# A change to a kernel

A Trainium2 kernel in raw Bass. Each change is traced through the code before it is run; then its result is given, and at the end why.

## The inputs

From the reference program:

~~~python
D_MODEL = 1024
BATCH = 1
SEQ = 512
DEPTH = 1
N_META = 16
BLOCK = 128
META_PAD = BLOCK - N_META
RET_HEADS = 4
RET_DK = D_MODEL // 8
RET_DV = D_MODEL // 4
DIFF_HEADS = 8
DIFF_HD = D_MODEL // 16
DIFF_VD = 2 * DIFF_HD
CONV_WIDTH = D_MODEL
CONV_K = 3
N_BRANCH = 3
BRANCH_W = D_MODEL
D_FF = 4 * D_MODEL
EPS = 1e-6
NEG_INF = -1e30
IN_WIDTHS = (RET_HEADS * RET_DK, RET_HEADS * RET_DK, RET_HEADS * RET_DV, RET_HEADS * RET_DV,
             2 * DIFF_HEADS * DIFF_HD, 2 * DIFF_HEADS * DIFF_HD, DIFF_HEADS * DIFF_VD,
             CONV_WIDTH, CONV_WIDTH, CONV_WIDTH, N_BRANCH * D_MODEL)
D_IN = sum(IN_WIDTHS)
GRID_W = 64
CTX_LEN = 256
N_HEADS_NA = 8
HEAD_DIM_NA = 64
WIN_H = 8
WIN_W = 16
NA_QCOLS = 16
NA_KCOLS = 32
N_HEADS_MLA = 8
MLA_Q_RANK = 768
MLA_KV_RANK = 256
MLA_NOPE_DIM = 64
MLA_ROPE_DIM = 32
MLA_V_DIM = 64
D_FF_2 = 2816
ROPE_BASE = 10000.0
RMS_EPS = 1e-6
ATTN_QBLOCK = 128
N_MOD = 9
HALF_STEP = 0.5
NA_WIDTH = N_HEADS_NA * HEAD_DIM_NA
def setup_inputs(seed=0):
    out = dict(first_inputs(seed))
    for name, value in second_inputs(seed + 1).items():
        if name != "x":
            out[name + "_2"] = value
    return out
def setup_inputs(seed=0):
    import zlib
    import numpy as np
    out = dict(_drawn_inputs(seed))
    spreads = {}
    factors = {'diff_subln_w': 7.076,
     'norm2_w': 3.551,
     'final_norm_w': 2.859,
     'norm_g_2': 5.271,
     'b_gate_2': 5.153,
     'g_q_lora_2': 8.0,
     'g_kv_lora_2': 8.0,
     'rpb_2': 8.0}
    for name, (base, spread) in spreads.items():
        noise = np.random.default_rng([zlib.crc32(name.encode()), seed]).standard_normal(out[name].shape)
        drawn = base * np.exp(spread * noise) if base else spread * noise
        out[name] = jnp.asarray(drawn.astype(out[name].dtype))
    for name, factor in factors.items():
        out[name] = (out[name] * factor).astype(out[name].dtype)
    return out
~~~

## The kernel

This version passes the check below. Parts that the changes do not touch are left out, as marked.

~~~python
import math
from contextlib import ExitStack
import numpy as np
import concourse.bass as bass
from concourse import mybir
F32 = mybir.dt.float32
F32R = mybir.dt.float32r
ALU = mybir.AluOpType
ACT = mybir.ActivationFunctionType
AX = mybir.AxisListType.X
P = 128
D = 1024
KC = D // P
SEQ = 512
META = 16
T1 = META + SEQ
# ... lines 17 to 21 left out
TILES = [(0, META)] + [(META + P * t, P) for t in range(NT)]
RET_H, RET_DK, RET_DV = 4, P, 2 * P
DIFF_H = 8
W_RQ, W_RK, W_RV, W_RG = 0, 512, 1024, 2048
# ... lines 26 to 29 left out
GRID_W, GRID_H = 64, 8
# ... lines 31 to 37 left out
NA_START = [8 * min(max(16 * t - 8, 0), 32) for t in range(NT)]
# ... lines 39 to 42 left out
    at = 0
# ... lines 44 to 49 left out
def shape_constants():
# ... lines 51 to 59 left out
    put("slope8", 8.0 * 2.0 ** -(np.arange(DIFF_H) + 1.0)[None, :])
# ... lines 61 to 63 left out
    for t in (0, 1, 3):
        ws = np.clip(16 * t + b - 8, 0, GRID_W - 16)
        kc = NA_START[t] // GRID_H + a
        kinds.append(np.where((kc >= ws) & (kc < ws + 16), 0.0, NEG))
# ... lines 68 to 86 left out
class Count:
    def __init__(self, base, *terms):
        self.base, self.terms = base, terms
    def __add__(self, n):
        return Count(self.base + n, *self.terms)
    @property
    def slot(self):
        return self.base % 2
    def value(self, add=0):
        v = self.base + add
        for reg, step in self.terms:
            v = reg * step + v
# ... lines 99 to 104 stand in the diff
def val(count):
    return count.value() if isinstance(count, Count) else count
def alone(eng, passed):
    eng.sem_inc(passed, 1)
U_RET = 0
U_BR = [RET_H * 6, RET_H * 6 + 16 + DIFF_H * 3, RET_H * 6 + 32 + DIFF_H * 3 + KC * 3]
U_DIFF = U_BR[0] + 16
# ... lines 112 to 122 left out
G1 = [(0, T1 // 2), (T1 // 2, T1 // 2)]
# ... lines 124 to 126 left out
def build(nc, I, out):
    with ExitStack() as ctx:
# ... lines 129 to 133 left out
        def at(name, off, shape, dt=F32):
            return nc.alloc_sbuf_tensor_at(name, [P] + list(shape), dt, offset=base0 + off)
        top = [0]
        def seq(name, shape, dt=F32):
# ... lines 138 to 154 left out
        PH = top[0]
        def cst(name, lo=0, hi=P):
            a, n = _C[name]
            return const[lo:hi, a:a + n]
# ... lines 159 to 162 left out
        ACT_B = KC * T1 * 4
        X = at("x1", PH, [KC, T1])
        HH = at("h_hi", PH + ACT_B, [KC, T1], F32R)
        HL = at("h_lo", PH + 2 * ACT_B, [KC, T1], F32R)
# ... lines 167 to 169 left out
        SCR = PH + 6 * ACT_B
        tmp = [at(f"tmp{s}", SCR + s * 4 * T1, [T1]) for s in range(2)]
        sqb = [at(f"square{s}", SCR + (2 + s) * 4 * T1, [T1]) for s in range(2)]
        ssq = at("ssq", SCR + 4 * 4 * T1, [T1])
        rstd = at("rstd", SCR + 5 * 4 * T1, [T1])
        S1 = SCR + 6 * 4 * T1
# ... lines 176 to 185 left out
        rY = at("ret_y", o, [5, RET_DV]); o += 4 * 5 * RET_DV
        bst = at("bn_stats", o, [5, 6]); o += 128
        bag = at("bn_aggr", o, [5, 2]); o += 64
        rvar = at("ret_var", o, [5]); o += 32
# ... lines 190 to 197 stand in the diff
        dT = [at(f"diff_pT{s}", o + s * 4 * 5 * P, [5, P]) for s in range(2)]; o += 8 * 5 * P
        dV = at("diff_v", o, [5, P]); o += 20 * P
        dO = at("diff_o", o, [5, P]); o += 20 * P
        dOn = at("diff_on", o, [5, P]); o += 20 * P
# ... lines 202 to 285 left out
        G = [ps(f"unit_acc{s}", 1024) for s in range(2)]
# ... lines 287 to 289 left out
        lo_split = sem("lo_split")
        unit_done = sem("unit_done")
        evicted = [sem(f"evicted{s}") for s in range(2)]
# ... lines 293 to 317 left out
        br_lo = sem("branch_ready")
        mg_add = sem("merged_added"); mg_hi = sem("merged_hi_done")
        d_bias = sem("diff_bias_ready"); d_qk = sem("diff_qk"); d_log = sem("diff_logits"); d_exp = sem("diff_exp")
        d_att = sem("diff_att"); d_tr = sem("diff_tr"); d_at = sem("diff_at"); d_pv = sem("diff_pv")
        d_o = sem("diff_o_out"); d_vt = sem("diff_vt"); d_v = sem("diff_v_ready"); d_ss = sem("diff_ss_ready")
        d_pow = sem("diff_pow"); d_on = sem("diff_on_ready"); d_ot = sem("diff_ot"); d_hi = sem("diff_hi")
# ... lines 324 to 341 left out
        def two(ap, n):
            return ap.rearrange("p (s n) -> p s n", s=2)
        def acc(t, geo, rows=P, lo=0):
            n = geo[0][1]
            if len(geo) == 1:
                return t[lo:rows, 0:n]
            return t[:, :].rearrange("p (s n) -> p s n", s=2)[lo:rows, :, 0:n]
# ... lines 349 to 353 left out
        def landed(eng, v):
            eng.wait_ge(raw_landed[v.slot], val(Count(16 * (v.base // 2) + 16, *((r, 8 * st) for r, st in v.terms))))
# ... lines 356 to 360 left out
        def _(sp):
# ... lines 362 to 376 left out
            def load(u, src, kc, n):
                if u.terms or u.base >= 2:
                    sp.wait_ge(lo_split, val(u + (-1)))
                if u.terms:
                    alone(sp, sp_passed)
                sp.dma_start(raw[u.slot][:, 0:kc, 0:n], src.rearrange("(k p) n -> p k n", p=P)).then_inc(
# ... lines 383 to 394 left out
            def ret_cols(h, k):
                c, step = ((W_RQ, P), (W_RK, P), (W_RV, 256), (W_RV + P, 256), (W_RG, 256), (W_RG + P, 256))[k]
# ... lines 397 to 440 left out
            def load_swiglu(base, w1, w3, w2):
                with sp.Fori(0, 2) as part:
                    with sp.Fori(0, 8) as n:
                        for e, w in enumerate((w1, w3)):
                            load(Count(base + e, (part, 24), (n, 2)), cols(w, part * D + n * P), KC, P)
                    with sp.Fori(0, 4) as i:
                        for e in range(2):
                            load(Count(base + 16 + e, (part, 24), (i, 2)),
                                 I[w2][0, bass.ds(part * D, D), bass.ds(i * 256 + e * P, P)], KC, P)
                with sp.Fori(0, 6) as n:
                    for e, w in enumerate((w1, w3)):
                        load(Count(base + 48 + e, (n, 2)), cols(w, n * P + 2 * D), KC, P)
                with sp.Fori(0, 4) as i:
                    for e in range(2):
                        load(Count(base + 60 + e, (i, 2)),
# ... lines 456 to 463 left out
            with sp.Fori(0, 2) as i:
                for e in range(2):
                    for k, c in enumerate((W_QA, W_KA, W_VA)):
# ... lines 467 to 487 left out
                sp.dma_start(grid[16 * t:16 * t + 16, :, :], orow[t % 2][:, :]).then_inc(o_st[t % 2], 16)
            for s in range(2):
                sp.wait_ge(o_st[s], 32)
        @block.tensor
# ... lines 492 to 509 stand in the diff
                pe.wait_ge(nrm_add, NSQ[norms[0]])
                for j, (a, m) in enumerate(geo):
                    last = pe.matmul(A[0][:, 512 * j:512 * j + m], ones, src[:, a:a + m], start=True, stop=True)
                last.then_inc(nrm_sum, 1)
# ... lines 514 to 520 left out
            for c in range(KC):
                if c >= 2:
                    pe.wait_ge(xT_out, val(c - 1))
                for t, (q0, n) in enumerate(TILES):
                    dst = A[c % 2][:, 512:512 + n] if t == 0 else A[c % 2][:, P * (t - 1):P * t]
                    last = tr(dst, xt[t][0:n, P * c:P * (c + 1)], n)
                last.then_inc(xT_done, 1)
            sum_squares(ssq, G1)
            def retention(h):
                u = Count(U_RET, (h, 6))
                for k in range(3):
                    unit(u + k, HH, HL, G1, ready=(ap_lo, 0) if k == 0 else None)
                for s in range(2):
                    pe.wait_ge(evicted[s], val(u.turns() + 2))
                for c, (q0, n) in enumerate(TILES):
# ... lines 536 to 543 left out
                unit(u + 3, HH, HL, G1)
                for s in range(2):
                    pe.wait_ge(evicted[s], val(u.turns() + 3))
                pe.wait_ge(r_st, val(Count(5, (h, 5))))
                for half in range(2):
                    for t, (q0, n) in reversed(list(enumerate(TILES))):
                        a = (t - 1) * RET_DV + half * P
                        dst = A[1][0:n, half * P:half * P + P] if t == 0 else A[0][:, a:a + P]
                        last = tr(dst, rvT[half][:, q0:q0 + n])
                last.then_inc(r_vt, 1)
                unit(u + 4, HH, HL, G1)
                pe.wait_ge(r_v, val(Count(1, (h, 1))))
                for t, (q0, n) in reversed(list(enumerate(TILES))):
                    dst = A[1][0:n, 0:RET_DV] if t == 0 else A[0][:, (t - 1) * RET_DV:t * RET_DV]
                    for c in range(t, -1, -1):
                        k0, kn = TILES[c]
                        a = ST_AT[c] + q0 - k0
                        last = pe.matmul(dst, rST[0:kn, a:a + n], rV[0:kn, c, :], start=(c == t), stop=(c == 0))
                last.then_inc(r_pv, 1)
                unit(u + 5, HH, HL, G1)
                pe.wait_ge(r_y, val(Count(1, (h, 1))))
                for half in range(2):
                    for t, (q0, n) in reversed(list(enumerate(TILES))):
# ... lines 567 to 570 left out
                retention(h)
            def merge(r):
                with pe.Fori(0, KC) as n:
                    u = Count(U_BR[r], (n, 2))
# ... lines 575 to 585 stand in the diff
                    for m in range(2):
                        r = slice(64 * m, 64 * m + 64)
                        last = pe.matmul(A[0][0:n, 512 * m:512 * m + min(w, 512)], dq[r, q0:q0 + n],
                                         dk[r, 0:min(w, 512)], start=True, stop=True)
                    if w > 512:
                        for m in range(2):
                            r = slice(64 * m, 64 * m + 64)
                            last = pe.matmul(A[1][0:n, 512 * m:512 * m + w - 512], dq[r, q0:q0 + n],
                                             dk[r, 512:w], start=True, stop=True)
# ... lines 595 to 603 stand in the diff
                    for c in range(t, 0, -1):
                        tr(A[1][:, 512 + P * (c - 1):512 + P * (c - 1) + n],
                           p[0:n, TILES[c][0]:TILES[c][0] + P], n)
# ... lines 607 to 615 stand in the diff
                        kn = TILES[c][1]
# ... lines 617 to 657 stand in the diff
                    unit(Count(U_CONV + k, (i, 6)), HH, HL, G1)
            merge(2)
            def ada_unit(a):
                pe.wait_ge(ada_landed[a.slot], val(Count(16 * (a.base // 2) + 16, *((r, 8 * st) for r, st in a.terms))))
                dst = A[1][:, bass.ds(a.value() * 2 + 512, 2)]
                for k in range(KC):
                    last = pe.matmul(dst, araw[a.slot][:, k, :], silu_c[:, k, :], start=(k == 0), stop=(k == KC - 1))
                last.then_inc(ada_used, 1)
            pe.wait_ge(cols_act, 1)
            for n in range(KC):
                unit(Count(U_OUT + n), MH, ML, G1, ready=(m_lo, 0))
                ada_unit(Count(n))
            sum_squares(ssq, G1)
            with pe.Fori(0, FF1 // D) as part:
                with pe.Fori(0, 4) as i:
                    for e in range(2):
                        unit(Count(U_FF + e, (part, 16), (i, 2)), HH, HL, G1, ready=(ap_lo, KC))
                        ada_unit(Count(8 + e, (part, 16), (i, 2)))
                with pe.Fori(0, 4) as i:
                    for e in range(2):
                        u = Count(U_FF + 8 + e, (part, 16), (i, 2))
                        pe.wait_ge(ff_lo, val(Count(8, (part, 8))))
                        unit(u, BH, BL, G1)
                        ada_unit(Count(16 + e, (part, 16), (i, 2)))
            sum_squares(ssq, G1)
# ... lines 683 to 692 left out
            def swiglu(base, geo, ap0, f0):
                with pe.Fori(0, 2) as part:
                    with pe.Fori(0, 8) as n:
                        for e in range(2):
                            unit(Count(base + e, (part, 24), (n, 2)), H2H, H2L, geo,
                                 ready=(ap_lo, ap0) if e == 0 else None)
                    with pe.Fori(0, 4) as i:
                        for e in range(2):
                            pe.wait_ge(ff_lo, val(Count(f0 + 8, (part, 8))))
                            unit(Count(base + 16 + e, (part, 24), (i, 2)), UH2, UL2, geo)
# ... lines 703 to 712 left out
            def na_pair(p, u):
                for k in range(3):
                    unit(u + k, H2H, H2L, GL if k == 0 else G2, ready=(ap_lo, 3 * KC) if k == 0 else None)
                for k in range(3):
                    pe.wait_ge(evicted[(u + k).slot], val((u + k).turns() + 2))
# ... lines 718 to 728 left out
                def qk(s):
                    e, t = divmod(s, NT)
                    if s >= 2:
                        pe.wait_ge(n_exp, val(at_(s - 1)))
                    r = slice(64 * e, 64 * e + 64)
                    a = CTX + NA_START[t]
                    q = nq[r, P * t:P * t + P]
                    b = 512 * (s % 2)
                    pe.matmul(A[0][:, b:b + 256], q, nk[r, a:a + 256], start=True, stop=True)
                    pe.matmul(A[0][:, b + 256:b + 512], q, nk[r, 0:CTX], start=True, stop=True).then_inc(n_qk, 1)
# ... lines 739 to 785 left out
            def mla_head(h):
                u = Count(U_MLA, (h, 2))
                unit(u, CQH, CQL, GS, kc=6, n=QK)
                pe.wait_ge(evicted[u.slot], val(u.turns() + 2))
                pe.matmul(A[1][0:QK, 0:SEQ], cst("rot", 0, QK), mq[0:QK, :], start=True, stop=True).then_inc(k_rot, 1)
                unit(u + 1, CKH, CKL, G2, kc=2)
                pe.wait_ge(evicted[(u + 1).slot], val((u + 1).turns() + 2))
# ... lines 793 to 797 left out
                def qk(t):
                    if t:
                        pe.wait_ge(k_exp, val(Count(t, (h, 4))))
                    for a, m in ((0, 512), (512, T2 - 512)):
                        last = pe.matmul(A[0][:, a:a + m], mq[0:QK, P * t:P * t + P], mk[0:QK, a:a + m],
                                         start=True, stop=True)
                    last.then_inc(k_qk, 1)
# ... lines 805 to 866 left out
        def _(act):
            for s in range(2):
                act.sem_inc(evicted[s], 1)
            def split(v):
                act.drain()
                landed(act, v)
                if v.terms or v.base >= 2:
                    act.wait_ge(unit_done, val(v + (-1)))
                act.activation(wh[v.slot][:, :, :], raw[v.slot][:, :, :], ACT.Copy).then_inc(hi_split, 1)
            def done(u):
                act.drain()
                act.wait_ge(unit_done, val(u + 1))
# ... lines 879 to 884 left out
            def root(dst, geo, features):
# ... lines 886 to 890 left out
                act.activation(like(dst[:, n0:n1], geo), acc(A[0], geo), ACT.Sqrt, bias=eps_col,
                               scale=1.0 / features).then_inc(nrm_root, 1)
            def hi_part(dst, src):
                nap[0] += 1
                act.wait_ge(ap_tmp, nap[0])
                act.activation(dst, src, ACT.Copy).then_inc(ap_hi, 1)
# ... lines 897 to 906 left out
            root(rstd, G1, D)
            for c in range(KC):
                hi_part(HH[:, c, :], tmp[c % 2][:, :])
            with act.Fori(0, RET_H) as h:
                u = Count(U_RET, (h, 6))
                for k, dst in enumerate((rq, rk, rvT[0], rvT[1])):
                    done(u + k)
                    act.activation(two(dst[:, :], T1 // 2), acc(G[k % 2], G1), ACT.Copy).then_inc(evicted[k % 2], 1)
                    split(u + k + 2)
                act.wait_ge(r_vt, val(Count(1, (h, 1))))
                act.activation(rV[:, 1:5, :], A[0][:, :].rearrange("p (t n) -> p t n", t=4), ACT.Copy)
                act.activation(rV[0:META, 0, :], A[1][0:META, 0:RET_DV], ACT.Copy).then_inc(r_v, 1)
                for k in (4, 5):
                    done(u + k)
                    act.activation(two(rg[k - 4][:, :], T1 // 2), acc(G[k % 2], G1), ACT.Silu).then_inc(
                        evicted[k % 2], 1)
                    split(u + k + 2)
                for half in range(2):
                    act.wait_ge(r_tmp, val(Count(half + 1, (h, 2))))
                    act.activation(BH[:, bass.ds(h * 2 + half, 1), :], tmp[half][:, :].unsqueeze(1),
                                   ACT.Copy).then_inc(r_hi, 1)
            def merge(r):
                with act.Fori(0, KC) as n:
                    u = Count(U_BR[r], (n, 2))
                    done(u)
                    act.wait_ge(evicted[(u + -1).slot], val((u + -1).turns() + 2))
                    act.activation(two(sg[0][:, :], T1 // 2), acc(G[u.slot], G1), ACT.Sigmoid).then_inc(
                        evicted[u.slot], 1)
                    split(u + 2)
                    split(u + 3)
                    if r == 2:
# ... lines 938 to 946 stand in the diff
                    act.wait_ge(d_log, val(cnt(5 - t)))
                    for m in range(2):
                        p = dL[t % 2][m][0:n, 0:q0 + n]
                        last = act.activation(p, p, ACT.Exp, bias=dnb[0:n, t % 2, m:m + 1], scale=0.125,
                                              accum_out=dsum[0:n, t % 2, m:m + 1])
                    last.then_inc(d_exp, 1)
                def copy_pT(t):
                    q0, n = TILES[t]
                    act.drain()
                    act.wait_ge(d_tr, val(cnt(5 - t)))
                    last = act.activation(dT[t % 2][0:META, 0, 0:n], meta_pT(t, n), ACT.Copy)
                    if t:
                        last = act.activation(dT[t % 2][:, 1:t + 1, :],
                                              A[1][:, 512:512 + P * t].rearrange("p (c n) -> p c n", n=P), ACT.Copy)
                    last.then_inc(d_at, 1)
                def out_o(t):
                    q0, n = TILES[t]
                    act.drain()
                    act.wait_ge(d_pv, val(cnt(5 - t)))
                    act.activation(dO[0:n, t, :], A[1][0:n, 256:384], ACT.Copy)
                    act.activation(dsq[0:n, :], A[1][0:n, 256:384], ACT.Square,
                                   accum_out=dss[0:n, t:t + 1]).then_inc(d_o, 1)
                head = i * 2 + e
# ... lines 970 to 989 stand in the diff
                copy_pT(3)
                exps(1)
# ... lines 992 to 1011 stand in the diff
                    u = Count(U_CONV + 3 * e, (i, 6))
                    for k, dst in enumerate((cb, cc)):
                        s = (u + k).slot
                        done(u + k)
                        act.activation(two(dst[:, :], T1 // 2), acc(G[s], G1), ACT.Copy).then_inc(evicted[s], 1)
# ... lines 1017 to 1019 left out
                    act.activation(BH[:, bass.ds(i * 2 + e, 1), :], cy[:, :].unsqueeze(1), ACT.Copy).then_inc(c_hi, 1)
            merge(2)
            for n in range(KC):
                u = Count(U_OUT + n)
                split(u + 2)
                act.wait_ge(evicted[u.slot], val(u.turns() + 2))
                square(X[:, n, :], sqb, T1)
            root(rstd, G1, D)
            for c in range(KC):
                hi_part(HH[:, c, :], tmp[c % 2][:, :])
            with act.Fori(0, FF1 // D) as part:
                with act.Fori(0, 4) as i:
                    for e in range(2):
                        u = Count(U_FF + e, (part, 16), (i, 2))
                        done(u)
                        act.activation(two(sqb[0][:, :], T1 // 2), acc(G[u.slot], G1), ACT.Relu).then_inc(ff_r, 1)
                        split(u + 2)
                        act.wait_ge(evicted[u.slot], val(u.turns() + 2))
                        act.activation(BH[:, bass.ds(i * 2 + e, 1), :], sqb[1][:, :].unsqueeze(1),
                                       ACT.Copy).then_inc(ff_hi, 1)
                with act.Fori(0, 4) as i:
                    for e in range(2):
                        split(Count(U_FF + 10 + e, (part, 16), (i, 2)))
            for s in range(2):
                u = Count(U_FA - 2 + s)
                act.wait_ge(evicted[u.slot], val(u.turns() + 2))
# ... lines 1046 to 1048 left out
            root(rstd, G1, D)
            def squares2(src, n0, ready):
                act.drain()
                act.wait_ge(ap_lo, nap[0])
                for c in range(KC):
                    ready(c)
# ... lines 1055 to 1072 left out
            def swiglu(base, geo, n0, f0, final):
                g0 = geo[0][0]
                def up(u, n):
                    done(u)
                    act.activation(like(tm2[0][:, n0:T2], geo), acc(G[u.slot], geo), ACT.Silu).then_inc(
# ... lines 1078 to 1080 left out
                    act.wait_ge(evicted[(u + 1).slot], val((u + 1).turns() + 2))
                    act.activation(UH2[:, bass.ds(n, 1), n0:T2], tm2[1][:, n0:T2].unsqueeze(1),
                                   ACT.Copy).then_inc(ff_hi, 1)
# ... lines 1084 to 1096 left out
                for u in last_two:
                    act.wait_ge(evicted[u.slot], val(u.turns() + 2))
# ... lines 1099 to 1104 left out
            with act.Fori(0, 2) as i:
                for p in range(2):
                    u = Count(U_NA + 3 * p, (i, 6))
                    for k, (dst, geo) in enumerate(((nq, GL), (nk, G2), (nvT, G2))):
                        s = (u + k).slot
                        done(u + k)
                        act.activation(like(dst[:, :], geo), acc(G[s], geo), ACT.Copy).then_inc(evicted[s], 1)
# ... lines 1112 to 1120 left out
            for c in range(4):
                act.wait_ge(n_ot, c + 1)
                act.activation(NA_OH[:, c, :], A[c % 2][:, 0:SEQ], ACT.Copy).then_inc(n_hi, 1)
# ... lines 1124 to 1126 left out
            for k in range(2):
                u = Count(U_LORA + k)
                done(u)
                act.activation(two(ckvT[:, k, :], T2 // 2), acc(G[u.slot], G2), ACT.Copy).then_inc(evicted[u.slot], 1)
# ... lines 1131 to 1135 left out
            act.activation(two(mkr[:, :], T2 // 2)[0:QK], acc(G[u.slot], G2, QK), ACT.Copy).then_inc(evicted[u.slot], 1)
# ... lines 1137 to 1141 left out
            for k in range(6):
                u = Count(U_LORA + 3 + k)
                done(u)
                act.activation(cqT[:, k, :], acc(G[u.slot], GS), ACT.Copy).then_inc(evicted[u.slot], 1)
# ... lines 1146 to 1152 left out
            with act.Fori(0, 8) as h:
                u = Count(U_MLA, (h, 2))
                done(u)
                act.activation(mq[0:QK, :], acc(G[u.slot], GS, QK), ACT.Copy).then_inc(evicted[u.slot], 1)
# ... lines 1157 to 1160 left out
                act.activation(two(mvT[:, :], T2 // 2)[NOPE:P], acc(G[s], G2, P, NOPE), ACT.Copy).then_inc(evicted[s], 1)
                split(u + 3)
                def exps(t):
                    b = t % 2
                    act.drain()
                    act.wait_ge(k_log, val(Count(t + 1, (h, 4))))
                    act.activation(mP[b][:, :], A[0][:, 0:T2], ACT.Exp, bias=mst[:, b, 1:2], scale=QK ** -0.5,
                                   accum_out=mst[:, b, 2:3]).then_inc(k_exp, 1)
                exps(0)
                for t in range(NT):
# ... lines 1171 to 1174 left out
                    act.activation(mT[b][:, 0:4, :], A[1][:, 0:512].rearrange("p (c n) -> p c n", n=P),
                                   ACT.Copy).then_inc(k_at, 1)
            for c in range(4):
                act.wait_ge(k_ot, c + 1)
                act.activation(ML_OH[:, c, :], A[c % 2][:, 0:SEQ], ACT.Copy).then_inc(k_hi, 1)
            with act.Fori(0, KC) as n:
# ... lines 1181 to 1189 left out
                act.activation(MH2[:, bass.ds(n, 1), :], tm2[0][:, 0:SEQ].unsqueeze(1), ACT.Copy).then_inc(mg_hi, 1)
            with act.Fori(0, 4) as i:
                for e in range(2):
                    u = Count(U_OUT2 + e, (i, 2))
                    done(u)
                    act.activation(Y2[:, bass.ds(i * 2 + e, 1), CTX:T2], acc(G[u.slot], GS).unsqueeze(1),
                                   ACT.Copy).then_inc(evicted[u.slot], 1)
# ... lines 1197 to 1207 left out
        def _(pool):
# ... lines 1209 to 1212 left out
            with pool.Fori(0, DIFF_H) as h:
                pool.wait_ge(d_ss, val(Count(1, (h, 1))))
                pool.tensor_tensor(dpow[:, :], dss2[:, :], minus_half[:, 0:5], ALU.pow).then_inc(d_pow, 1)
# ... lines 1216 to 1229 left out
        def _(dve):
            def split(v):
                dve.wait_ge(hi_split, val(v + 1))
                s = v.slot
                dve.tensor_tensor(wl[s][:, :, :], raw[s][:, :, :], wh[s][:, :, :].bitcast(F32),
                                  ALU.subtract).then_inc(lo_split, 1)
            def done(u):
                dve.drain()
                dve.wait_ge(unit_done, val(u + 1))
            nsq, nroot, nap = [0], [0], [0]
            def add_square(dst, buf, n, first):
# ... lines 1241 to 1244 left out
                if first:
                    dve.tensor_copy(dst, b).then_inc(nrm_add, 1)
                else:
                    dve.tensor_tensor(dst, dst, b, ALU.add).then_inc(nrm_add, 1)
# ... lines 1249 to 1254 left out
            def scaled(chunks, bufs, hi, lo, scale):
                n0 = nap[0]
                def low(c):
                    dve.wait_ge(ap_hi, n0 + c + 1)
                    dve.tensor_tensor(lo(c), bufs(c), hi(c).bitcast(F32), ALU.subtract).then_inc(ap_lo, 1)
# ... lines 1260 to 1296 left out
            with dve.Fori(0, RET_H) as h:
# ... lines 1298 to 1312 left out
                for t, (q0, n) in enumerate(TILES):
                    dve.bn_stats(bst[0:n, t, :], head_psum(t, n))
                dve.drain()
                for t, (q0, n) in enumerate(TILES):
# ... lines 1317 to 1321 left out
                for t, (q0, n) in enumerate(TILES):
# ... lines 1323 to 1333 left out
                for half in range(2):
                    dve.wait_ge(r_hi, val(Count(half + 1, (h, 2))))
                    dve.tensor_tensor(BL[:, bass.ds(h * 2 + half, 1), :], tmp[half][:, :].unsqueeze(1),
                                      BH[:, bass.ds(h * 2 + half, 1), :].bitcast(F32), ALU.subtract).then_inc(br_lo, 1)
                dve.drain()
            def merge(r):
                with dve.Fori(0, KC) as n:
                    u = Count(U_BR[r], (n, 2))
                    split(u + 2)
                    done(u + 1)
                    s = (u + 1).slot
                    g = two(sg[0][:, :], T1 // 2)
                    mg = MG[:, bass.ds(n, 1), :]
                    if r == 0:
                        dve.tensor_tensor(mg.rearrange("p a (s n) -> p (a s) n", s=2), acc(G[s], G1), g,
                                          ALU.mult).then_inc(evicted[s], 1)
                    else:
                        dve.tensor_tensor(two(tmp[0][:, :], T1 // 2), acc(G[s], G1), g, ALU.mult).then_inc(evicted[s], 1)
# ... lines 1352 to 1355 left out
                    split(u + 3)
                    if r == 2:
                        dve.drain()
                        dve.wait_ge(mg_hi, val(Count(1, (n, 1))))
# ... lines 1360 to 1368 stand in the diff
                    r0 = T1 - P - q0
# ... lines 1370 to 1376 stand in the diff
                        dve.tensor_tensor_reduce(dL[b][m][0:n, 0:w1], A[0][0:n, 512 * m:512 * m + w1],
                                                 dR[0:n, r0:r0 + w1], 1.0, 3 * NEG * 1e7, ALU.add, ALU.max,
                                                 dmax[0:n, 0, m:m + 1])
                    if w > 512:
                        dve.drain()
                        for m in range(2):
                            dve.tensor_tensor_reduce(dL[b][m][0:n, 512:w], A[1][0:n, 512 * m:512 * m + w - 512],
                                                     dR[0:n, r0 + 512:r0 + w], 1.0, dmax[0:n, 0, m:m + 1],
                                                     ALU.add, ALU.max, dmax[0:n, 1, m:m + 1])
                    dve.drain()
                    dve.tensor_scalar(dnb[0:n, b, :], dmax[0:n, 1 if w > 512 else 0, :], -0.125, None,
                                      ALU.mult).then_inc(d_log, 1)
                def combine(t):
                    q0, n = TILES[t]
                    w, b = q0 + n, t % 2
                    dve.drain()
                    dve.wait_ge(d_exp, val(cnt(5 - t)))
                    dve.reciprocal(drc[0:n, b, :], dsum[0:n, b, :])
                    dve.drain()
                    dve.tensor_scalar(dlr[0:n, b, :], drc[0:n, b, 1:2], small[0:n, 1:2], None, ALU.mult)
                    dve.drain()
                    p0, p1 = dL[b][0][0:n, 0:w], dL[b][1][0:n, 0:w]
                    dve.tensor_scalar(p1, p1, dlr[0:n, b, 0:1], None, ALU.mult)
                    dve.drain()
# ... lines 1401 to 1435 stand in the diff
                    u = Count(U_CONV + 3 * e, (i, 6))
                    split(u + 2)
                    split(u + 3)
                    done(u + 2)
                    s = (u + 2).slot
                    dve.tensor_tensor(two(cu[:, :], T1 // 2), acc(G[s], G1), two(cc[:, :], T1 // 2),
# ... lines 1442 to 1457 left out
                    dve.tensor_tensor(BL[:, c, :], cy[:, :].unsqueeze(1), BH[:, c, :].bitcast(F32),
                                      ALU.subtract).then_inc(br_lo, 1)
            merge(2)
            for n in range(KC):
                u = Count(U_OUT + n)
                done(u)
                x = two(X[:, n, :], T1 // 2)
                dve.tensor_tensor(x, acc(G[u.slot], G1), x, ALU.add).then_inc(evicted[u.slot], 1)
# ... lines 1466 to 1470 left out
            scaled(KC, lambda c: tmp[c % 2][:, :], lambda c: HH[:, c, :], lambda c: HL[:, c, :], weighted(8))
            with dve.Fori(0, FF1 // D) as part:
                with dve.Fori(0, 4) as i:
                    for e in range(2):
                        u = Count(U_FF + e, (part, 16), (i, 2))
                        dve.drain()
                        dve.wait_ge(ff_r, val(Count(1 + e, (part, 8), (i, 2))))
                        dve.scalar_tensor_tensor(out=two(sqb[1][:, :], T1 // 2), in0=acc(G[u.slot], G1), scalar=0.0,
                                                 in1=two(sqb[0][:, :], T1 // 2), op0=ALU.max,
# ... lines 1480 to 1482 left out
                        dve.wait_ge(ff_hi, val(Count(1 + e, (part, 8), (i, 2))))
# ... lines 1484 to 1486 left out
                with dve.Fori(0, 4) as i:
                    for e in range(2):
# ... lines 1489 to 1491 left out
                        dve.tensor_tensor(x, acc(G[u.slot], G1), x, ALU.add).then_inc(evicted[u.slot], 1)
# ... lines 1493 to 1539 left out
            def swiglu(base, geo, n0, f0, final, shift):
                def up(u, n, fcount):
# ... lines 1542 to 1544 left out
                    dve.wait_ge(evicted[u.slot], val(u.turns() + 2))
# ... lines 1546 to 1599 left out
            with dve.Fori(0, 2) as i:
                for p in range(2):
# ... lines 1602 to 1613 left out
                    def cnt(k):
                        return Count(k + 8 * p, (i, 16))
                    def logits(s):
                        e, t = divmod(s, NT)
                        b = s % 2
                        kind = (0, 1, 1, 2)[t]
                        dve.drain()
                        if t == 0:
                            dve.wait_ge(n_bias, val(Count(2 * p + e + 1, (i, 4))))
                        dve.wait_ge(n_qk, val(cnt(s + 1)))
                        alone(dve, dve_passed)
                        dve.tensor_tensor_reduce(nP[b][:, 0:256], A[0][:, 512 * b:512 * b + 256],
                                                 nBs[e][:, kind, :],
                                                 1.0, 3 * NEG * 1e7, ALU.add, ALU.max, nst[:, b, 0:1])
                        dve.tensor_reduce(nst[:, b, 1:2], A[0][:, 512 * b + 256:512 * b + 512], AX, ALU.max)
                        dve.drain()
                        dve.tensor_tensor(nst[:, b, 2:3], nst[:, b, 0:1], nst[:, b, 1:2], ALU.max)
                        dve.drain()
                        dve.tensor_scalar(nst[:, b, 3:4], nst[:, b, 2:3], -0.125, None, ALU.mult).then_inc(n_log, 1)
                    def copy_pT(s):
                        b = s % 2
                        dve.wait_ge(n_tr, val(cnt(s + 1)))
# ... lines 1636 to 1641 left out
                    def out_o(s):
                        e, t = divmod(s, NT)
                        dve.wait_ge(n_pv, val(cnt(s + 1)))
# ... lines 1645 to 1726 left out
            with dve.Fori(0, KC) as n:
                u = Count(U_GATE, (n, 4))
                for k in range(2):
# ... lines 1730 to 1733 left out
                    dve.wait_ge(evicted[v.slot], val(v.turns() + 2))
                    dve.tensor_tensor(tm2[k][:, 0:SEQ], acc(G[s], GS), sgl[k][:, :], ALU.mult).then_inc(evicted[s], 1)
# ... lines 1736 to 1782 left out
~~~

## The check

Each version is built for the chip and then run in the instruction-level simulator with its race detector on. The run must end, and the outputs must be finite and agree with the reference within bounds. A version can fail by a data race, a semaphore race, a deadlock, NaN or inf, wrong values, a read of memory that it has not written, or a refusal by the build. The simulator fills memory that was never written with NaN and refuses most reads of bytes that still belong to an earlier tile.

## Change 1, to the kernel above

~~~diff
--- before.py
+++ after.py
@@ -99,6 +99,8 @@
         return v
     def turns(self):
         return Count(self.base // 2, *((reg, step // 2) for reg, step in self.terms))
+def turn(i, base, step):
+    return Count(base + i * step) if isinstance(i, int) else Count(base, (i, step))
 def flat(ap, n):
     names = " ".join(f"d{i}" for i in range(len(ap.shape)))
     return ap.rearrange(f"{names} -> ({names})").rearrange("(r n) -> r n", n=n)
@@ -190,8 +192,8 @@
         rpow = at("ret_rstd", o, [5]); o += 32
         SCR_USED = o
         o = S1
-        dq = at("diff_q", o, [T1]); o += 4 * T1
-        dk = at("diff_k", o, [T1]); o += 4 * T1
+        dqs = [at("diff_q0", o, [T1]), at("diff_q1", SCR + 2 * 4 * T1, [T1])]; o += 4 * T1
+        dks = [at("diff_k0", o, [T1]), at("diff_k1", SCR + 3 * 4 * T1, [T1])]; o += 4 * T1
         dvT = at("diff_vT", o, [T1]); o += 4 * T1
         dR = at("diff_bias", o, [T1]); o += 4 * T1
         dL = [[at(f"diff_p{s}{m}", o + (2 * s + m) * 4 * T1, [T1]) for m in range(2)] for s in range(2)]; o += 16 * T1
@@ -492,18 +494,21 @@
         def _(pe):
             def tr(dst, src, k=P, k0=0):
                 return pe.transpose(dst, src, ident[k0:k0 + k, k0:k0 + k])
-            def unit(u, hi, lo, geo, kc=KC, n=P, ready=None):
-                pe.wait_ge(lo_split, val(u + 1))
-                pe.wait_ge(evicted[u.slot], val(u.turns() + 1))
+            def unit(u, hi, lo, geo, kc=KC, n=P, ready=None, part=None):
+                k0, k1 = part or (0, kc)
+                if k0 == 0:
+                    pe.wait_ge(lo_split, val(u + 1))
+                    pe.wait_ge(evicted[u.slot], val(u.turns() + 1))
                 s = u.slot
-                for k in range(kc):
+                for k in range(k0, k1):
                     if ready is not None:
                         pe.wait_ge(ready[0], ready[1] + k + 1)
                     for i, (w, x) in enumerate(((wh, hi), (wh, lo), (wl, hi))):
                         for j, (a, m) in enumerate(geo):
                             last = pe.matmul(G[s][0:n, 512 * j:512 * j + m], w[s][:, k, 0:n], x[:, k, a:a + m],
                                              start=(k == 0 and i == 0), stop=(k == kc - 1 and i == 2))
-                last.then_inc(unit_done, 1)
+                if k1 == kc:
+                    last.then_inc(unit_done, 1)
             norms = [0]
             def sum_squares(src, geo):
                 norms[0] += 1
@@ -575,11 +580,18 @@
                     unit(u, HH, HL, G1)
                     unit(u + 1, BH, BL, G1, ready=(br_lo, KC * r))
             merge(0)
-            def diff_head(h, u):
+            def diff_head(i, e, more):
+                u = turn(i, U_DIFF + 3 * e, 6)
+                dq, dk = dqs[e], dks[e]
+                def fill(k, k0, k1):
+                    if more:
+                        unit(u + 3 + k, HH, HL, G1, part=(k0, k1))
+                def cnt(k):
+                    return turn(i, k + 5 * e, 10)
                 def qk(t):
                     q0, n = TILES[t]
                     if t < 4:
-                        pe.wait_ge(d_log, val(Count(4 - t, (h[0], 5 * h[1])) + 5 * h[2]))
+                        pe.wait_ge(d_log, val(cnt(4 - t)))
                     w = q0 + n
                     if t == 0:
                         alone(pe, pe_passed)
@@ -595,9 +607,9 @@
                     last.then_inc(d_qk, 1)
                 def transpose_p(t):
                     q0, n = TILES[t]
-                    pe.wait_ge(d_att, val(Count(5 - t, (h[0], 5 * h[1])) + 5 * h[2]))
+                    pe.wait_ge(d_att, val(cnt(5 - t)))
                     if t < 4:
-                        pe.wait_ge(d_at, val(Count(4 - t, (h[0], 5 * h[1])) + 5 * h[2]))
+                        pe.wait_ge(d_at, val(cnt(4 - t)))
                     p = dL[t % 2][0]
                     if t == 0:
                         alone(pe, pe_passed)
@@ -607,9 +619,9 @@
                     tr(meta_pT(t, n), p[0:n, 0:META], n).then_inc(d_tr, 1)
                 def pv(t):
                     q0, n = TILES[t]
-                    pe.wait_ge(d_at, val(Count(5 - t, (h[0], 5 * h[1])) + 5 * h[2]))
+                    pe.wait_ge(d_at, val(cnt(5 - t)))
                     if t < 4:
-                        pe.wait_ge(d_o, val(Count(4 - t, (h[0], 5 * h[1])) + 5 * h[2]))
+                        pe.wait_ge(d_o, val(cnt(4 - t)))
                     if t == 0:
                         alone(pe, pe_passed)
                     for c in range(t, -1, -1):
@@ -617,41 +629,51 @@
                         last = pe.matmul(A[1][0:n, 256:384], dT[t % 2][0:kn, c, 0:n], dV[0:kn, c, :],
                                          start=(c == t), stop=(c == 0))
                     last.then_inc(d_pv, 1)
-                unit(u, HH, HL, G1)
-                unit(u + 1, HH, HL, G1)
                 for k in range(2):
                     pe.wait_ge(evicted[(u + k).slot], val((u + k).turns() + 2))
-                pe.wait_ge(br_lo, val(Count(KC + h[2], (h[0], h[1]))))
+                pe.wait_ge(br_lo, val(turn(i, KC + e, 2)))
                 qk(4)
-                unit(u + 2, HH, HL, G1)
+                fill(0, 0, 3)
                 qk(3)
                 pe.wait_ge(evicted[u.slot], val((u + 2).turns() + 2))
                 for t, (q0, n) in reversed(list(enumerate(TILES))):
                     dst = A[1][0:n, P:2 * P] if t == 0 else A[1][:, 512 + P * (t - 1):512 + P * t]
                     last = tr(dst, dvT[:, q0:q0 + n])
                 last.then_inc(d_vt, 1)
-                pe.wait_ge(d_v, val(Count(1 + h[2], (h[0], h[1]))))
+                fill(0, 3, 8)
+                pe.wait_ge(d_v, val(turn(i, 1 + e, 2)))
                 transpose_p(4)
                 qk(2)
+                fill(1, 0, 3)
                 pv(4)
                 transpose_p(3)
                 qk(1)
+                fill(1, 3, 6)
                 pv(3)
                 transpose_p(2)
                 qk(0)
+                fill(1, 6, 8)
                 pv(2)
                 transpose_p(1)
+                fill(2, 0, 1)
                 pv(1)
                 transpose_p(0)
+                fill(2, 1, 2)
                 pv(0)
-                pe.wait_ge(d_on, val(Count(1 + h[2], (h[0], h[1]))))
+                fill(2, 2, 6)
+                pe.wait_ge(d_on, val(turn(i, 1 + e, 2)))
                 for t, (q0, n) in reversed(list(enumerate(TILES))):
                     dst = A[1][:, 0:n] if t == 0 else A[0][:, P * (t - 1):P * t]
                     last = tr(dst, dOn[0:n, t, :], n)
                 last.then_inc(d_ot, 1)
-            with pe.Fori(0, DIFF_H // 2) as i:
+                fill(2, 6, 8)
+            for k in range(3):
+                unit(Count(U_DIFF + k), HH, HL, G1)
+            with pe.Fori(0, DIFF_H // 2 - 1) as i:
                 for e in range(2):
-                    diff_head((i, 2, e), Count(U_DIFF + 3 * e, (i, 6)))
+                    diff_head(i, e, True)
+            for e in range(2):
+                diff_head(DIFF_H // 2 - 1, e, e == 0)
             merge(1)
             with pe.Fori(0, KC // 2) as i:
                 for k in range(6):
@@ -938,9 +960,19 @@
                         act.wait_ge(mg_add, val(Count(1, (n, 1))))
                         act.activation(MH[:, bass.ds(n, 1), :], MG[:, bass.ds(n, 1), :], ACT.Copy).then_inc(mg_hi, 1)
             merge(0)
-            def diff_head(i, e, u):
+            def diff_project(u, k, e):
+                v = u + k
+                done(v)
+                act.activation(two((dqs[e], dks[e], dvT)[k][:, :], T1 // 2), acc(G[v.slot], G1),
+                               ACT.Copy).then_inc(evicted[v.slot], 1)
+                split(v + 2)
+            def diff_head(i, e, more):
+                u = turn(i, U_DIFF + 3 * e, 6)
                 def cnt(k):
-                    return Count(k + 5 * e, (i, 10))
+                    return turn(i, k + 5 * e, 10)
+                def next_head(k):
+                    if more:
+                        diff_project(u + 3, k, 1 - e)
                 def exps(t):
                     q0, n = TILES[t]
                     act.drain()
@@ -970,20 +1002,14 @@
                 act.drain()
                 act.activation(dR[:, :], rel[:, :], ACT.Copy,
                                scale=cst("slope8")[:, bass.ds(head, 1)]).then_inc(d_bias, 1)
-                for k, dst in enumerate((dq, dk, dvT)):
-                    s = (u + k).slot
-                    done(u + k)
-                    act.activation(two(dst[:, :], T1 // 2), acc(G[s], G1), ACT.Copy).then_inc(evicted[s], 1)
-                    if k < 2:
-                        split(u + k + 2)
                 exps(4)
-                split(u + 4)
-                exps(3)
                 act.drain()
-                act.wait_ge(d_vt, val(Count(1 + e, (i, 2))))
+                act.wait_ge(d_vt, val(turn(i, 1 + e, 2)))
                 act.activation(dV[0:META, 0, :], A[1][0:META, P:2 * P], ACT.Copy)
                 act.activation(dV[:, 1:5, :], A[1][:, 512:1024].rearrange("p (c n) -> p c n", n=P),
                                ACT.Copy).then_inc(d_v, 1)
+                exps(3)
+                next_head(0)
                 copy_pT(4)
                 exps(2)
                 out_o(4)
@@ -992,20 +1018,26 @@
                 out_o(3)
                 copy_pT(2)
                 exps(0)
+                next_head(1)
                 out_o(2)
                 copy_pT(1)
                 out_o(1)
                 copy_pT(0)
                 out_o(0)
-                act.wait_ge(d_ot, val(Count(1 + e, (i, 2))))
+                act.wait_ge(d_ot, val(turn(i, 1 + e, 2)))
                 act.activation(BH[:, bass.ds(head, 1), META:T1], A[0][:, 0:SEQ].unsqueeze(1), ACT.Copy,
                                scale=small[:, 0:1])
                 act.activation(BH[:, bass.ds(head, 1), 0:META], A[1][:, 0:META].unsqueeze(1), ACT.Copy,
                                scale=small[:, 0:1]).then_inc(d_hi, 1)
+                next_head(2)
             act.wait_ge(rel_in, 16)
-            with act.Fori(0, DIFF_H // 2) as i:
+            for k in range(3):
+                diff_project(Count(U_DIFF), k, 0)
+            with act.Fori(0, DIFF_H // 2 - 1) as i:
                 for e in range(2):
-                    diff_head(i, e, Count(U_DIFF + 3 * e, (i, 6)))
+                    diff_head(i, e, True)
+            for e in range(2):
+                diff_head(DIFF_H // 2 - 1, e, e == 0)
             merge(1)
             with act.Fori(0, KC // 2) as i:
                 for e in range(2):
@@ -1360,9 +1392,10 @@
                         dve.tensor_tensor(ML[:, bass.ds(n, 1), :], mg, MH[:, bass.ds(n, 1), :].bitcast(F32),
                                           ALU.subtract).then_inc(m_lo, 1)
             merge(0)
-            def diff_head(i, e, u):
+            def diff_head(i, e, more):
+                u = turn(i, U_DIFF + 3 * e, 6)
                 def cnt(k):
-                    return Count(k + 5 * e, (i, 10))
+                    return turn(i, k + 5 * e, 10)
                 def logits(t):
                     q0, n = TILES[t]
                     w, b = q0 + n, t % 2
@@ -1370,7 +1403,7 @@
                     w1 = min(w, 512)
                     dve.drain()
                     if t == 4:
-                        dve.wait_ge(d_bias, val(Count(1 + e, (i, 2))))
+                        dve.wait_ge(d_bias, val(turn(i, 1 + e, 2)))
                     dve.wait_ge(d_qk, val(cnt(5 - t)))
                     alone(dve, dve_passed)
                     for m in range(2):
@@ -1401,35 +1434,36 @@
                     dve.scalar_tensor_tensor(out=p0, in0=p0, scalar=drc[0:n, b, 0:1], in1=p1, op0=ALU.mult,
                                              op1=ALU.subtract).then_inc(d_att, 1)
                 head = i * 2 + e
-                split(u + 2)
-                split(u + 3)
-                logits(4)
-                combine(4)
-                split(u + 4)
-                logits(3)
-                combine(3)
-                for t in (2, 1, 0):
+                for t in (4, 3, 2, 1, 0):
                     logits(t)
                     combine(t)
+                    if more and t in (3, 0):
+                        split(u + (5 if t == 3 else 6))
                 dve.drain()
                 dve.wait_ge(d_o, val(cnt(5)))
                 dve.tensor_scalar(dss2[:, :], dss[:, :], 1.0 / P, EPS, ALU.mult, ALU.add).then_inc(d_ss, 1)
-                dve.wait_ge(d_pow, val(Count(1 + e, (i, 2))))
+                dve.wait_ge(d_pow, val(turn(i, 1 + e, 2)))
                 dve.tensor_tensor(dOn[:, :, :], dO[:, :, :], dpow[:, :].unsqueeze(2).to_broadcast([P, 5, P]),
                                   ALU.mult).then_inc(d_on, 1)
-                dve.wait_ge(d_hi, val(Count(1 + e, (i, 2))))
+                dve.wait_ge(d_hi, val(turn(i, 1 + e, 2)))
                 c = bass.ds(head, 1)
                 dve.scalar_tensor_tensor(out=BL[:, c, META:T1], in0=A[0][:, 0:SEQ].unsqueeze(1), scalar=small[:, 0:1],
                                          in1=BH[:, c, META:T1].bitcast(F32), op0=ALU.mult, op1=ALU.subtract)
                 dve.scalar_tensor_tensor(out=BL[:, c, 0:META], in0=A[1][:, 0:META].unsqueeze(1), scalar=small[:, 0:1],
                                          in1=BH[:, c, 0:META].bitcast(F32), op0=ALU.mult,
                                          op1=ALU.subtract).then_inc(br_lo, 1)
+                if more:
+                    split(u + 7)
             dve.drain()
             dve.memset(dO[:, :, :], 0.0)
             dve.memset(dss[:, :], 1.0)
-            with dve.Fori(0, DIFF_H // 2) as i:
+            for k in range(3):
+                split(Count(U_DIFF + 2 + k))
+            with dve.Fori(0, DIFF_H // 2 - 1) as i:
                 for e in range(2):
-                    diff_head(i, e, Count(U_DIFF + 3 * e, (i, 6)))
+                    diff_head(i, e, True)
+            for e in range(2):
+                diff_head(DIFF_H // 2 - 1, e, e == 0)
             merge(1)
             with dve.Fori(0, KC // 2) as i:
                 for e in range(2):
~~~

### Trace

1. Hunks in order.
   - `turn` gives a register or constant Count.
   - `dq`/`dk` become pairs `dqs`/`dks`; the second copies lie at SCR+2·4·T1 and SCR+3·4·T1, the bytes of `sqb[0]`, `sqb[1]`.
   - `unit` gains `part`: waits only at k0 == 0, increment only at k1 == kc.
   - PE `diff_head`: the next head's three units are spread in pieces into G; waits are rewritten through `turn`; units 0 to 2 precede the loop; the loop has 3 trips, then two unrolled heads.
   - ACT: `diff_project` evicts and splits; the dV copy precedes `exps(3)`; `next_head` is called three times.
   - DVE: splits move to u+5, u+6, u+7, with a prologue of three.

2. Unit numbers. U_DIFF = 24+16 = 40; U_BR[1] = 24+16+24+24−24+... needs resolving: the formula `RET_H * 6 + 32 + DIFF_H * 3 + KC * 3` belongs to U_BR[2], and U_BR[1] = 24+16+24 = 64. Heads use 40..63, so merge(1) starts at 64.

3. Are splits issued once each, in the same order, on both engines?
   - merge(0)'s last trip has u = 38 and splits 40 and 41.
   - ACT prologue: `diff_project(Count(U_DIFF), k, 0)` gives split(42), 43, 44. DVE prologue: `split(Count(U_DIFF + 2 + k))` gives 42, 43, 44.
   - Head 0 (u=40): ACT `next_head(k)` uses v = 43+k and splits 45, 46, 47; DVE splits u+5 = 45, 46, 47. Head 3 (u=49): 54, 55, 56 on both. Head 6 (i=3 constant, u=40+18 = 58, e == 0 so more): 63, 64, 65. Head 7: none.
   - merge(1) at u=64 splits 66 and 67 and needs 64 and 65 already made. The sequence is gapless.

4. Slots and evictions. Step 6 keeps parity, so `slot` from the base is right; `turns` uses step 3. Unit 43 (slot 1) waits evicted[1] ≥ 22; one initial increment plus odd units 1..41 (21 of them) is 22. Unit 44 waits evicted[0] ≥ 23: one plus even units 0..42 (22). Unit 45 waits evicted[1] ≥ 23, met by unit 43's eviction in `next_head(0)`. Constant heads: u=58 asks evicted[0] ≥ 31; even units 0..58 are 30, plus one. These agree.

5. Deadlock, prologue. PE unit 42 waits lo_split ≥ 43; ACT evicts 40, then its split(42) needs unit_done ≥ 41; DVE follows. Split(43) needs unit 41 and split(44) unit 42. Loads: `load(v)` waits lo_split ≥ v−1, so 44 needs split 42. The prologue drains.

6. Deadlock, head 0, walked across engines.
   - PE qk(4), then fill(0,0,3) with lo_split 44 from the prologue. DVE logits(4) gives d_log 1, releasing qk(3). PE then waits for dvT (unit 42, evicted already), transposes, raises d_vt, and finishes unit 43 with fill(0,3,8) before waiting d_v.
   - ACT: exps(4), d_vt, dV, d_v, exps(3) on d_log 2, then done(43), which PE reached without needing d_v. DVE combine(3), then split(45) on hi_split 46.
   - PE transpose_p(4) needs d_att 1; qk(2) needs d_log 2; fill(1,0,3) needs lo_split 45, from the prologue; pv(4) needs d_at 1 from copy_pT(4), after next_head(0).
   - Does `next_head(1)` wait on a unit PE cannot finish? It sits after exps(0). PE runs qk(0) on d_log 4, then fill(1,6,8) ending unit 44, before pv(2). So pv(2), which needs d_at 3 and d_o 2, both issued earlier by ACT, does not block it.
   - fill(2,0,1) waits lo_split ≥ 46, DVE's split(45) after combine(3). pv(1) needs copy_pT(1), after next_head(1), already released. DVE split(46) follows combine(0) and needs only that ACT split.
   - `next_head(2)` comes after d_hi; PE ends unit 45 with fill(2,6,8) right after d_ot. DVE raises br_lo before split(47). No cycle.

7. Head seams. A middle head 3 (i=1, e=1): cnt(5−t) at t=4 is 1+5+10 = 16, after 15 earlier increments. br_lo asks 8+1+2 = 11: retention 8 plus heads 0 to 2. At head 7, 8+1+6 = 15. Its first fill, unit u+3 = 52, needs split 52, which is head 2's u+6 (u=46). Unit 53 needs split 53, head 2's u+7. Both precede.

8. Can ACT overwrite q or k still being read? In head 1, `next_head(0)` writes dqs[0], last read by head 0's qk(0). ACT's exps(0) of head 0 waited d_log 5, which DVE raised after d_qk 5, and that increment rides on qk(0)'s last matmul. dks[0] likewise. dvT is single: it is rewritten in next_head(2), after ACT waited d_vt of the same head. Both hold.

9. Do the `sqb` bytes carry something else meanwhile? Printed uses are `square(X[:, n, :], sqb, T1)` plus ff afterwards. merge uses `tmp[0]` and `sg`; tmp ends at SCR+2·4·T1, ssq starts at SCR+4·4·T1, and S1 lies beyond, so sizes of T1 fit exactly. Every read of dqs[1] follows its eviction through PE's `evicted` wait. The later ACT squares follow exps(0) of head 7 on ACT. Any user in left-out lines cannot be checked; none is printed.

10. PSUM. G and A are separate 1024-column tensors: two banks each. The Trainium skill's PSUM page says a first matmul clears bits only in its own bank and quadrants, so an open group in G survives the qk, transpose and pv matmuls in A between the pieces. `start` only at k == 0 and `stop` at kc−1 keep one group over the pieces. A concurrent engine on a G bank would collide, but each eviction waits unit_done and each reuse waits evicted.

11. The moved dV copy. PE writes A[1] 128:256 and 512:1024 after d_log 1, whose increment follows DVE's reads of A[1] for t=4. ACT reads after d_vt, and PE next writes A[1] only after d_v. Meanwhile logits(3) has w=400 and touches A[0] alone. dV's previous readers ended before out_o(0) through d_pv. The order of copy_pT, exps and out_o afterwards is otherwise kept; meta_pT's place is not printed.

12. wh and wl reuse: ACT split(v) waits unit_done ≥ v−1, meaning unit v−2 is complete; since unit_done rises only on a unit's last piece, a half-filled unit keeps its weights. DVE's low split follows hi_split. dR of the next head is written after ACT saw d_log 5 of the former. dO and dss are rewritten only after pv(4), behind br_lo, which follows DVE's reads.

13. Build. Constant heads give `bass.ds(6, 1)` and integer waits; `val` of a Count without terms is its integer base. Operand dtypes and shapes are unchanged, and other `unit` calls get the default part (0, kc).

14. Weighing: no count, order or buffer fails. The riskiest access is ACT's early write into dqs[1−e], closed by `act.wait_ge(d_log, val(cnt(5 - t)))` at t=0 of the previous head. What remains is the unseen use of the `sqb` bytes. The forecast is a pass.

Verdict before the run: it passes the check (chance of passing: 90 in 100).

### Result

The version passed the check.

## Why change 1 passed

A near version failed with a data race:

~~~text
PsumBankConflict: PSUM bank conflict (core 0): DVE READ(aux1) and the earlier PE WRITE(aux1) both use PSUM bank 6, partitions 0-31, and nothing orders them: the earlier instruction is PE instruction #2282 and engine DVE is only synchronized with PE instructions through #2277.
Prior Instruction I-1905 :  PE Matmult out=[dt.float32@aux1_set+128:[[1024, 16], [1, 128]]] in=[dt.float32@const_55_set:[[481, 128], [1, 128]], dt.float32@diff_vT_99_set:[[528, 128], [1, 16]]] start_tensor_calc=True stop_tensor_calc=True is_transpose=True tile_size=(128, 32) tile_position=(0, 0)  update:S[diff_vt]++1
[cut]
~~~

From that version to this one:

~~~diff
--- before.py
+++ after.py
@@ -634,4 +634,6 @@
                 pe.wait_ge(br_lo, val(turn(i, KC + e, 2)))
                 qk(4)
+                fill(0, 0, 3)
+                qk(3)
                 pe.wait_ge(evicted[u.slot], val((u + 2).turns() + 2))
                 for t, (q0, n) in reversed(list(enumerate(TILES))):
@@ -639,7 +641,5 @@
                     last = tr(dst, dvT[:, q0:q0 + n])
                 last.then_inc(d_vt, 1)
-                fill(0, 0, 4)
-                qk(3)
-                fill(0, 4, 8)
+                fill(0, 3, 8)
                 pe.wait_ge(d_v, val(turn(i, 1 + e, 2)))
                 transpose_p(4)
~~~

The easiest place to break is the transpose of `dvT` into `A[1]` early in each head. At t=4, w = 400+128 = 528, so `qk(4)` leaves 16 columns per map in `A[1]`, at 0:16 and 512:528, and DVE's `logits(4)` reads them there. The transposes then write 128:256 and 512:1024 of the same two banks.

`qk(3)` stands before them and begins with `pe.wait_ge(d_log, val(cnt(4 - t)))`, for head 0 `d_log` ≥ 1. That increment rides on the `tensor_scalar` which follows DVE's reads and a drain.

The near version issued the transposes before `qk(3)`, leaving only the wait on `evicted`, which ACT raises. The message fits: DVE is synchronized with PE through #2277, and the writer #2282 is the fifth instruction after it, the last of five transposes (16 partitions, `diff_vT`, update `diff_vt`). The DVE reader is not named; it is likely the t=4 `tensor_tensor_reduce` on `A[1][0:n, 0:16]`.

The deciding rule comes from the message and the PSUM skill page: two engines on one bank and 32-partition quadrant must be ordered, even at disjoint columns. The kernel before change 1 was protected by the same `qk(3)` before the transposes.

On a chip. No chip run of this version is shown, and a pass in the simulator leaves that open.

The trace in hindsight. The forecast was right. Step 11 decided it: it places the `A[1]` writes "after d_log 1, whose increment follows DVE's reads of A[1] for t=4", which is exactly the order the near version lacked. Step 14 nevertheless ranked the write into `dqs[1−e]` as riskiest. Step 9 rested partly on left-out lines for users of the `sqb` bytes, step 10 on the left-out definition of `A`, and step 11 on the unprinted `meta_pT`; the pass settles these for the simulator's check only.

To carry over. When work on one queue is interleaved or moved, look in what was moved for a wait that also guards later writes: here the `d_log` wait inside `qk(3)` protects the PSUM banks that the `dvT` transposes overwrite. Compare banks and quadrants rather than columns.
